# A change to a kernel

A Trainium2 kernel in raw Bass. Each change is traced through the code before it is run; then its result is given, and at the end why.

## The inputs

From the reference program:

~~~python
D_MODEL = 1024
BATCH = 1
SEQ = 256
DEPTH = 2
N_MIXERS = 2
N_MOBA = (DEPTH + 1) // 2
N_GDN = DEPTH // 2
MOBA_HEAD_DIM = 128
MOBA_HEADS = D_MODEL // MOBA_HEAD_DIM
MOBA_WIDTH = MOBA_HEADS * MOBA_HEAD_DIM
MOBA_BLOCK = 256
MOBA_TOP_K = 3
MOBA_Q_CHUNK = 64
MOBA_IN = 4 * MOBA_WIDTH
GDN_HEAD_DIM = 128
GDN_HEADS = D_MODEL // GDN_HEAD_DIM
GDN_WIDTH = GDN_HEADS * GDN_HEAD_DIM
GDN_CONV = 4
GDN_CHUNK = 64
GDN_IN = 4 * GDN_WIDTH + 2 * GDN_HEADS
DEEPNORM_ALPHA = (2.0 * DEPTH) ** 0.25
DEEPNORM_BETA = (8.0 * DEPTH) ** -0.25
LN_EPS = 1e-5
RMS_EPS = 1e-6
L2_EPS = 1e-6
ADA_INIT_SCALE = 0.1
NEG = -1e30
DEPTH_2 = 1
F32 = jnp.float32
EPS = 1e-6
MEM_LEN = 256
GRID_W = 64
CONV_W = 3
ML_HEADS = 4
ML_HEAD_DIM = 128
ML_WIDTH = ML_HEADS * ML_HEAD_DIM
ML_CHUNK = 64
NA_HEADS = 8
NA_HEAD_DIM = 64
NA_WIDTH = NA_HEADS * NA_HEAD_DIM
NA_WIN_ROWS_MAX = 8
NA_WIN_COLS = 16
XA_HEADS = 4
XA_HEAD_DIM = 128
XA_WIDTH = XA_HEADS * XA_HEAD_DIM
N_BRANCHES = 3
D_FF = 2816
def setup_inputs(seed=0):
    out = dict(first_inputs(seed))
    for name, value in second_inputs(seed + 1).items():
        if name != "x":
            out[name + "_2"] = value
    return out
def setup_inputs(seed=0):
    import zlib
    import numpy as np
    out = dict(_drawn_inputs(seed))
    spreads = {}
    factors = {'ln_g': 3.083,
     'gdn_norm_w': 25.836,
     'b_ml_igate_2': 64.0,
     'b_ml_conv_2': 21.582,
     'ml_norm_g_2': 19.131,
     'na_rpb_2': 28.637,
     'mem_norm_g_2': 8.0,
     'b_merge_gate_2': 8.0,
     'b_ffn_conv_2': 20.674,
     'ln_b': 4.091,
     'ffn_norm_g_2': 5.72}
    for name, (base, spread) in spreads.items():
        noise = np.random.default_rng([zlib.crc32(name.encode()), seed]).standard_normal(out[name].shape)
        drawn = base * np.exp(spread * noise) if base else spread * noise
        out[name] = __import__('jax').numpy.asarray(drawn.astype(out[name].dtype))
    for name, factor in factors.items():
        out[name] = (out[name] * factor).astype(out[name].dtype)
    return out
~~~

## The kernel

This version passes the check below. Parts that the changes do not touch are left out, as marked.

~~~python
from contextlib import ExitStack
import numpy as np
import concourse.bass as bass
from concourse import mybir
F32 = mybir.dt.float32
F32R = mybir.dt.float32r
ALU = mybir.AluOpType
ACT = mybir.ActivationFunctionType
X = mybir.AxisListType.X
P = 128
D = 1024
KT = D // P
S = 256
# ... lines 14 to 16 left out
LN_EPS = 1e-5
EPS = 1e-6
FF = 2816
# ... lines 20 to 28 stand in the diff
_n = 0
for _name, _count in STAGES:
# ... lines 31 to 36 stand in the diff
          ("merge_b", 24), ("ffn_norm", 8), ("ffn_conv", 66), ("ffn_conv_b", 22), ("final_norm", 8),
          ("a_log", 1), ("dt_bias", 1), ("b_ig", 1), ("b_fg", 1)]
PCOL = {}
# ... lines 40 to 45 left out
CCOL = {}
# ... lines 47 to 56 left out
def _program(nc, io, ctx):
    def sb(name, shape, dt=F32):
        return ctx.enter_context(nc.sbuf_tensor(name, shape, dt))
# ... lines 60 to 73 left out
    for kinds, order in turns.items():
        for kind in kinds:
            at = 0
# ... lines 77 to 80 left out
    def sem(name):
        name = shared.get(name, name)
        if name not in sems:
            sems[name] = ctx.enter_context(nc.semaphore(name))
# ... lines 85 to 91 stand in the diff
    in_lo = sb("in_lo", [P, FT, S], F32R)
    x_t = sb("x_t", [P, KT, S])
    proj = sb("proj", [P, 32, S])
    params = sb("params", [P, NPARAM])
    consts = sb("consts", [P, NCONST])
# ... lines 97 to 105 stand in the diff
    gcol = sb("gcol", [P, 2, 2, 8])
    gexp = sb("gexp", [P, 3, 8])
    mcol = sb("mcol", [P, 2, 2, ML_ROWS])
    small = sb("small", [P, 2, 16])
    work = sb("work", [P, 5 * 1024])
    memkv = sb("memkv", [P, 8, S])
    mem_vnat = sb("mem_vnat", [P, 2, 4 * P])
    ps = ctx.enter_context(nc.psum_tensor("ps", [P, 8, 512], F32))
# ... lines 114 to 119 stand in the diff
    lg = [area(2048, 2, S), area(2560, 2, S)]
    pt = area(3072, 2, S)
    gated = [area(3584, S), area(3840, S)]
    bias = [area(4096, 2, S), area(4608, 2, S)]
    cin = [area((S + 3) * u, S + 3) for u in range(GROUP)]
    fbuf = [area(2048 + 512 * u, 2, S) for u in range(2)]
# ... lines 126 to 136 left out
    ones = consts[:, CCOL["fw"]:CCOL["fw"] + P]
    def param(name, k=0, n=1, rows_=P):
        return params[0:rows_, PCOL[name] + k:PCOL[name] + k + n]
# ... lines 140 to 142 left out
    def half(bank, k):
        return ps[:, bank, k * S:(k + 1) * S]
# ... lines 145 to 151 stand in the diff
    @block.sync
    def _(sp):
        sp.dma_start(params[:], io["params"]).then_inc(sem("params_in"), 16)
        sp.dma_start(consts[:], io["consts"]).then_inc(sem("consts_in"), 16)
# ... lines 156 to 173 stand in the diff
    @block.tensor
    def _(pe):
        def project(name, a_hi, a_lo, first_in=0, width=S):
# ... lines 177 to 183 stand in the diff
                        for k in range(UNIT):
                            mm = pe.matmul(out, w[:, u, k * P:(k + 1) * P], a[:, first_in + k, :],
                                           start=(n == 0 and k == 0), stop=(n == 2 and k == UNIT - 1))
                    mm.then_inc(unit_done, 1)
        def split_mm(out, u, blocks, start, stop):
# ... lines 189 to 194 left out
        def sum_tiles(out, src, ready, name, tiles=KT):
# ... lines 196 to 199 left out
        def transposes(src, tiles, banks, name, per_bank=2):
            for t in range(tiles):
                bank = banks[(t // 2) % len(banks)]
                if t % 2 == 0 and t // 2 >= len(banks):
                    pe.wait_ge(*after(f"{name}_natural", t // 2 - len(banks) + 1))
                for c in range(2):
                    mm = pe.transpose(ps[:, bank, (t % 2) * S + c * P:(t % 2) * S + (c + 1) * P],
                                      src[:, t, c * P:(c + 1) * P], ident)
                if t % 2 == 1:
                    mm.then_inc(sem(f"{name}_turned"), 1)
        def attention(name, heads, q, k, v):
# ... lines 211 to 218 left out
            for h in range(heads):
# ... lines 220 to 232 left out
                for kt in range(2):
                    vh = v(h, kt)
                    m = vh.shape[-1]
# ... lines 236 to 251 stand in the diff
            if centred:
                sum_tiles(half(4, 0), x_t, f"{tag}_res", f"{tag}_sum")
# ... lines 254 to 268 left out
        for t in range(16):
# ... lines 270 to 272 left out
            pe.matmul(half(t % 4, 0), ones, gsq[:, t % 4, :], start=True, stop=True).then_inc(sem("gdn_sum"), 1)
# ... lines 274 to 394 left out
        for h in range(4):
            pe.wait_ge(*after("ml_hsq", h + 1))
            pe.matmul(half(h, 0), ones, gsq[:, h, :], start=True, stop=True).then_inc(sem("ml_hsum"), 1)
# ... lines 398 to 407 left out
        project("merge", in_hi, in_lo)
        pe.wait_ge(*after("in6m_lo", 4))
        pe.wait_ge(*after("na_out", 8))
        pe.wait_ge(*after("xa_out", 4))
        first = FIRST["branch"]
# ... lines 413 to 419 stand in the diff
                mm.then_inc(unit_done, 1)
        pe.wait_ge(*after("in7_lo", KT))
        project("w_out", in_hi, in_lo)
        norm_sums("ffn", False)
        pe.wait_ge(*after("in8_lo", KT))
        project("ffn_up", in_hi, in_lo)
        pe.wait_ge(*after("in9_lo", FT))
# ... lines 427 to 433 stand in the diff
                split_mm(ps[:, u // 3, 0:S], u % GROUP, blocks, u % 3 == 0, u % 3 == 2).then_inc(unit_done, 1)
        norm_sums("final", False)
    @block.scalar
    def _(act):
        act_in = [0]
        def link(ins):
# ... lines 440 to 462 stand in the diff
            return evac
        def split(tag, tiles, src, ready, ready_at, base=0):
            for k in range(tiles):
                act.wait_ge(*after(ready, ready_at(k)))
                act.copy(in_hi[:, base + k, :], src(k)).then_inc(sem(f"{tag}_hi"), 1)
        def squares(tag, src, ready=None):
            for k in range(KT):
                if ready:
                    act.wait_ge(*after(ready, k + 1))
                act.activation(sq[:, k, :], src[:, k, :], ACT.Square).then_inc(sem(f"{tag}_sq"), 1)
# ... lines 473 to 483 left out
        def gdn_out_root(act, h):
# ... lines 485 to 487 left out
            act.activation(rb[:, h % 4, :], half(h % 4, 0), ACT.Sqrt, bias=eps_col(EPS), scale=1.0 / P
                           ).then_inc(sem("gdn_rms"), 1)
        act.sem_inc(taken, GROUP)
# ... lines 491 to 503 stand in the diff
            for g in range(tiles // 2):
                act.wait_ge(*after(f"{name}_turned", g + 1))
                act.copy(dst[:, :, 2 * g * P:2 * (g + 1) * P].rearrange("p c (t d) -> p t c d", t=2),
                         ps[:, banks[g % len(banks)], :].rearrange("p (t c d) -> p t c d", t=2, c=2)
                         ).then_inc(sem(f"{name}_natural"), 1)
        def attention(name, heads, finish):
            for h in range(heads + 1):
# ... lines 511 to 519 left out
                if h < heads:
                    act.wait_ge(*after(f"{name}_turned_p", h + 1))
                    if h >= 1:
                        act.wait_ge(*after(f"{name}_pv", h))
# ... lines 524 to 535 stand in the diff
            root(tag, LN_EPS)
            for k in range(KT):
                act.wait_ge(*after(f"{tag}_scaled", k + 1))
                act.activation(x_t[:, k, :], sq[:, k, :], ACT.Identity, bias=param("ln_b", 8 * layer + k)
                               ).then_inc(sem(f"{tag}_x"), 1)
            if out_h:
                for k in range(KT):
                    act.wait_ge(*after(f"{tag}_x", k + 1))
                    act.activation(h_t[:, k, :], x_t[:, k, :], ACT.Identity, bias=mod[:, 1, k:k + 1],
                                   scale=mod[:, 1, 8 + k:9 + k]).then_inc(sem("h1"), 1)
        layer_norm("ln0", 0, True)
        split("in2", KT, lambda k: h_t[:, k, :], "h1", lambda k: k + 1)
        act.activation(gexp[0:8, 2, 0:1], param("a_log", 0, 1, 8), ACT.Exp).then_inc(sem("gdn_a"), 1)
# ... lines 549 to 554 left out
        def evac_conv(i, u):
            act.wait_ge(*after("conv_free", i * GROUP + (u + 1)))
            act.copy(cin[u][:, 3:3 + S], ps[:, u, 0:S])
            act.activation(proj[:, bass.ds(i * GROUP + u, 1), :], ps[:, u:u + 1, 0:S], ACT.Copy,
                           scale=params[:, bass.ds(i * GROUP + (PCOL["gdn_conv"] + 72 + u), 1)]).then_inc(taken, 1)
        project("gdn_in", evac_conv, groups=6)
        project("gdn_in", plain(proj), first_group=6, groups=2)
        act.wait_ge(taken, all_taken("gdn_in"))
# ... lines 563 to 567 left out
        act.copy(gcol[:].rearrange("p a b c -> p (a b c)"), ps[:, 6, 0:32]).then_inc(sem("gdn_col_done"), 1)
# ... lines 569 to 579 left out
        for g in range(4):
# ... lines 581 to 591 left out
            for m in range(2):
                h = 2 * g + m
                for c in range(2):
                    j = 2 * m + c
                    act.activation(kdg[:, j, :], ps[:, 2, j * P:(j + 1) * P], ACT.Copy,
                                   scale=gexp[:, c, h:h + 1]).then_inc(sem("gdn_kdg"), 1)
# ... lines 598 to 638 left out
        act.wait_ge(taken, all_taken("w_in"))
# ... lines 640 to 649 left out
        for h in range(4):
# ... lines 651 to 655 left out
            act.copy(flat(pt), ps[:, 6, :]).then_inc(sem("ml_pt"), 1)
            act.wait_ge(*after("ml_pv", h + 1))
            act.copy(proj[:, h, :], half(7, 0)).then_inc(sem("ml_h"), 1)
# ... lines 659 to 665 left out
        def high_of(name, base, h, rows_):
# ... lines 667 to 669 left out
            act.copy(in_hi[p0:p0 + rows_, base + t, :], ps[p0:p0 + rows_, 7, 0:S]).then_inc(sem(f"{name}_high"), 1)
# ... lines 671 to 673 left out
        def evac_gate(i, u):
            act.activation(proj[:, bass.ds(i * GROUP + u, 1), :], ps[:, u:u + 1, 0:S], ACT.Sigmoid,
                           bias=params[:, bass.ds(i * GROUP + (PCOL["merge_b"] + u), 1)]).then_inc(taken, 1)
        act.wait_ge(*after("in6m_lo", 4))
# ... lines 678 to 684 stand in the diff
        root("ffn", EPS)
        split("in8", KT, lambda k: h_t[:, k, :], "ffn_h", lambda k: k + 1)
        first = FIRST["ffn_up"]
        with act.Fori(0, COUNT["ffn_up"] // GROUP) as i:
            for m in range(2):
                act.wait_ge(unit_done, i * GROUP + (first + 2 * m + 1))
                act.wait_ge(*after("ffn_pair_free", i * 2 + (m + 1)))
                act.copy(cin[m][:, 1:1 + S], ps[:, 2 * m, 0:S]).then_inc(taken, 1)
# ... lines 693 to 702 stand in the diff
        split("in9", FT, lambda k: proj[:, k, :], "ffn_pair_free", lambda k: 2 + k + 1)
        first = FIRST["ffn_down"]
        for n in range(COUNT["ffn_down"]):
            if n % 3 == 2:
# ... lines 707 to 713 stand in the diff
    def _(dve):
        count = [0]
        def link(ins):
# ... lines 717 to 741 stand in the diff
                dve.tensor_tensor(in_lo[:, base + k, :], src(k), in_hi[:, base + k, :].bitcast(F32), ALU.subtract
                                  ).then_inc(sem(f"{tag}_lo"), 1)
        def h_tile(k):
            return h_t[:, k, :]
        for m in range(GROUP):
            link(dve.memset(cin[m], 0.0))
        link(dve.memset(small[:, 1, 14:15], EPS))
# ... lines 749 to 774 stand in the diff
                    dve.wait_ge(*after(f"{name}_scores", h + 1))
                    if h >= 2:
# ... lines 777 to 784 left out
                    for qt in range(2):
                        ins = dve.tensor_scalar(lg[h % 2][:, qt, :], lg[h % 2][:, qt, :], a[:, qt:qt + 1], None, ALU.mult)
                    ins.then_inc(sem(f"{name}_probs"), 1)
                if h >= 1:
                    finish(h - 1)
        def low_of(name, base, h, rows_):
# ... lines 791 to 793 left out
            dve.tensor_tensor(in_lo[p0:p0 + rows_, base + t, :], ps[p0:p0 + rows_, 7, 0:S],
                              in_hi[p0:p0 + rows_, base + t, :].bitcast(F32), ALU.subtract).then_inc(sem(f"{name}_out"), 1)
        def moba_logits(h):
            for qt in range(2):
                ins = dve.scalar_tensor_tensor(lg[h % 2][:, qt, :], half(4 + h % 2, qt), float(P) ** -0.5,
                                               strip("neg", qt), ALU.mult, ALU.add)
            ins.then_inc(sem("moba_logits"), 1)
        def moba_finish(h):
# ... lines 802 to 804 left out
            dve.tensor_tensor(gated[h % 2], half(7, 0), proj[:, 24 + h, :], ALU.mult).then_inc(sem("moba_out"), 1)
            dve.wait_ge(*after("in1_hi", h + 1))
            dve.tensor_tensor(in_lo[:, h, :], gated[h % 2], in_hi[:, h, :].bitcast(F32), ALU.subtract
# ... lines 808 to 815 stand in the diff
            for k in range(KT):
                dve.scalar_tensor_tensor(x_t[:, k, :], proj[:, k, :], mod[:, layer, 16 + k:17 + k], x_t[:, k, :],
                                         ALU.mult, ALU.add).then_inc(sem(f"{tag}_res"), 1)
            dve.wait_ge(*after(f"{tag}_sum", 1))
            link(dve.tensor_scalar(stat[:, 0, :], half(4, 0), 1.0 / D, None, ALU.mult))
# ... lines 821 to 825 left out
            for k in range(KT):
                dve.scalar_tensor_tensor(sq[:, k, :], x_t[:, k, :], param("ln_g", 8 * layer + k), stat[:, 1, :],
                                         ALU.mult, ALU.mult).then_inc(sem(f"{tag}_scaled"), 1)
        def rms(tag, src, dst, gain, done):
            dve.wait_ge(*after(f"{tag}_root", 1))
            link(dve.reciprocal(stat[:, 1, :], stat[:, 1, :]))
            for k in range(KT):
                dve.scalar_tensor_tensor(dst[:, k, :], src[:, k, :], param(gain, k), stat[:, 1, :],
                                         ALU.mult, ALU.mult).then_inc(sem(done), 1)
# ... lines 835 to 837 left out
        dve.tensor_scalar(x_t[:], x_t[:], ALPHA, None, ALU.mult).then_inc(sem("x_alpha"), 1)
        for m in range(GROUP):
            dve.memset(cin[m][:, 0:3], 0.0).then_inc(sem("edges"), 1)
# ... lines 841 to 847 left out
        for c in range(2):
            ins = dve.tensor_tensor_scan(rows[0:8, 2, c * P:(c + 1) * P], rows[0:8, 4, c * P:(c + 1) * P],
                                         rows[0:8, 0, c * P:(c + 1) * P], 0.0, ALU.add, ALU.add)
        ins.then_inc(sem("gdn_rows"), 1)
        def conv(i, u):
            first = FIRST["gdn_in"]
            dve.wait_ge(taken, i * GROUP + (GROUP + first + u + 1))
            tile = proj[:, bass.ds(i * GROUP + u, 1), :]
            for n, tap in enumerate((2, 1, 0)):
                if n:
                    dve.wait_ge(*after("conv_tap", i * 8 + (2 * u + n)))
                ins = dve.scalar_tensor_tensor(tile, cin[u][:, tap:tap + S].rearrange("p (a b) -> p a b", a=1),
                                               params[:, bass.ds(i * GROUP + (PCOL["gdn_conv"] + 24 * tap + u), 1)],
                                               tile, ALU.mult, ALU.add)
                ins.then_inc(sem("conv_tap") if n < 2 else sem("conv_free"), 1)
# ... lines 863 to 865 left out
        for t in range(16):
            dve.wait_ge(*after("gdn_len", t + 1))
            link(dve.reciprocal(rb[:, t % 4, :], rb[:, t % 4, :]))
            dve.scalar_tensor_tensor(proj[:, t, :], proj[:, t, :], float(P) ** -0.5 if t < 8 else 1.0, rb[:, t % 4, :],
                                     ALU.mult, ALU.mult).then_inc(sem("gdn_unit"), 1)
# ... lines 871 to 873 left out
        for g in range(4):
            dve.wait_ge(*after("gdn_bc", g + 1))
            dve.wait_ge(*after("gdn_qe", 2 * (g + 1)))
            for m in range(2):
# ... lines 878 to 881 left out
                for c in range(2):
                    ins = dve.tensor_scalar(dec[:, 2 * m + c, :], ps[:, m, c * P:(c + 1) * P], gcol[:, 0, c, h:h + 1],
# ... lines 884 to 941 left out
        for t in range(8):
            if t >= 4:
                dve.wait_ge(*after("ml_qk", t - 3))
            out, src = gsq[:, t % 4, :], proj[:, t, :]
# ... lines 946 to 954 left out
        for h in range(4):
            dve.wait_ge(*after("ml_scores", h + 1))
            for d in range(2):
                for qt in range(2):
                    r = h + 32 * d
                    ins = dve.tensor_scalar(eb[:, 2 * d + qt, :], half(5, d), mcol[:, 0, qt, r:r + 1], 0.0,
                                            ALU.subtract, ALU.min)
            ins.then_inc(sem("ml_diff"), 1)
# ... lines 963 to 978 left out
            for qt in range(2):
                link(dve.tensor_scalar(wsum[:, qt, :], eb[:, qt, :], den[:, qt:qt + 1], None, ALU.mult))
                dve.scalar_tensor_tensor(wsum[:, qt, :], eb[:, 2 + qt, :], den[:, 2 + qt:3 + qt], wsum[:, qt, :],
                                         ALU.mult, ALU.add).then_inc(sem("ml_w"), 1)
        dve.wait_ge(*after("ml_o", 1))
        for h in range(4):
# ... lines 985 to 988 left out
            dve.tensor_tensor(proj[:, h, :], proj[:, h, :], proj[:, 12 + h, :], ALU.mult).then_inc(sem("ml_rms"), 1)
        split("in6m", 4, lambda k: proj[:, k, :], base=8)
        def na_logits(h):
            dve.wait_ge(*after("na_bias", h + 1))
            dve.scalar_tensor_tensor(flat(lg[h % 2]), ps[:, 4 + h % 2, :], 64.0 ** -0.5, flat(bias[h % 2]),
                                     ALU.mult, ALU.add).then_inc(sem("na_logits"), 1)
# ... lines 995 to 1000 left out
        dve.wait_ge(taken, all_taken("merge"))
        first = FIRST["branch"]
        for n in range(COUNT["branch"]):
            b, u = divmod(n, GROUP)
            dve.wait_ge(unit_done, first + n + 1)
# ... lines 1006 to 1008 left out
            if b == 0:
                ins = dve.tensor_tensor(dst, gate, out, ALU.mult)
            else:
                ins = dve.tensor_tensor(gate, gate, out, ALU.mult)
            ins.then_inc(taken, 1)
            if b:
                dve.wait_ge(taken, all_taken("branch", n + 1))
# ... lines 1016 to 1022 stand in the diff
        for k in range(KT):
            dve.tensor_tensor(x_t[:, k, :], x_t[:, k, :], proj[:, k, :], ALU.add).then_inc(sem("ffn_res"), 1)
# ... lines 1025 to 1027 left out
        for m in range(2):
            dve.memset(cin[m][:, 0:1], 0.0).then_inc(sem("edges"), 1)
            dve.memset(cin[m][:, 1 + S:2 + S], 0.0).then_inc(sem("edges"), 1)
        dve.wait_ge(*after("edges", GROUP + 4))
        dve.sem_inc(sem("ffn_pair_free"), 2)
        first = FIRST["ffn_up"]
# ... lines 1034 to 1049 stand in the diff
                                  ).then_inc(sem("ffn_pair_free"), 1)
# ... lines 1051 to 1063 stand in the diff
            for m in range(2):
                pool.wait_ge(*after("gdn_qe", 2 * g + m + 1))
                ins = pool.tensor_tensor(qg[:, m, :], qg[:, m, :], proj[:, 2 * g + m, P:S], ALU.mult)
            ins.then_inc(sem("gdn_qg"), 1)
# ... lines 1068 to 1073 left out
            pool.sem_inc(sem("gdn_t"), 1)
            pool.wait_ge(*after("gdn_a0", g + 1))
            incl = consts[:, CCOL["bw"] + P:CCOL["bw"] + 2 * P].rearrange("p (a b) -> p a b", a=1).to_broadcast([P, 4, P])
            pool.tensor_tensor(aqk, aqk, incl, ALU.mult).then_inc(sem("gdn_aqk"), 1)
            pool.wait_ge(*after("gdn_lt", g + 1))
            for lv in range(LEVELS):
# ... lines 1080 to 1084 left out
                pool.tensor_tensor(ctm, lt, mask, ALU.mult).then_inc(sem("gdn_ct"), 1)
        pool.wait_ge(*after("in3_lo", KT))
        pool.dma_start(proj[:, 8:16, :], io["mem_t"]).then_inc(sem("mem_in"), 16)
# ... lines 1088 to 1094 left out
        for h in range(8):
            if h >= 2:
                pool.wait_ge(*after("na_logits", h - 1))
            pool.dma_start(bias[h % 2], io["na_bias"][h]).then_inc(sem("na_bias_in"), 16)
            pool.wait_ge(*after("na_bias_in", 16 * (h + 1)))
            mask = consts[:, CCOL["colmask"]:CCOL["colmask"] + S].rearrange("p (a b) -> p a b", a=1).to_broadcast([P, 2, S])
            pool.tensor_tensor(bias[h % 2], bias[h % 2], mask, ALU.add).then_inc(sem("na_bias"), 1)
def _constants():
    i, j = np.meshgrid(np.arange(P), np.arange(P), indexing="ij")
    one, zero = np.ones((P, P)), np.zeros((P, P))
    out = {
# ... lines 1106 to 1109 left out
        "level": np.hstack([(i // (2 * s) == j // (2 * s)) & ((i // s) % 2 == 0) & ((j // s) % 2 == 1)
                            for s in (2 ** n for n in range(LEVELS))]),
    }
    c, w = np.arange(64), 16
    start = np.clip(c - w // 2, 0, 64 - w)
# ... lines 1115 to 1124 stand in the diff
def _tiles(a):
    return np.ascontiguousarray(a.T.reshape(-1, P, S).transpose(1, 0, 2))
def _columns(v):
    return np.asarray(v).reshape(-1, P).T
# ... lines 1129 to 1133 left out
def kernel(**inputs):
    import concourse.bacc as bacc
    from concourse.bass_utils import run_bass_kernel_spmd
    t = {k: np.asarray(v) for k, v in inputs.items()}
# ... lines 1138 to 1159 stand in the diff
    gates = w_in[:, 2048:2064]
    wide = np.zeros((D, 2 * ML_ROWS), np.float32)
# ... lines 1162 to 1182 left out
    io = {n: nc.dram_tensor(f"in_{n}", v.shape, F32, kind="ExternalInput").ap() for n, v in a.items()}
    io["out"] = nc.dram_tensor("out_t", (P, KT, S), F32, kind="ExternalOutput").ap()
# ... lines 1185 to 1188 left out
~~~

## The check

Each version is built for the chip and then run in the instruction-level simulator with its race detector on. The run must end, and the outputs must be finite and agree with the reference within bounds. A version can fail by a data race, a semaphore race, a deadlock, NaN or inf, wrong values, a read of memory that it has not written, or a refusal by the build. The simulator fills memory that was never written with NaN and refuses most reads of bytes that still belong to an earlier tile.

## Change 1, to the kernel above

~~~diff
--- before.py
+++ after.py
@@ -20,9 +20,11 @@
 FT = FF // P
 UNIT = 8
 GROUP = 4
-RAW = 2
+PAIR = 2
+RAW = 4
+ADA = 48
 LEVELS = 7
-STAGES = [("ada0", 24), ("moba_in", 32), ("ada1", 24), ("moba_out", 8), ("gdn_in", 32), ("gdn_out", 8),
+STAGES = [("moba_in", 32), ("moba_out", 8), ("gdn_in", 32), ("gdn_out", 8),
           ("mem_kv", 8), ("w_in", 32), ("merge", 24), ("branch", 12), ("w_out", 8), ("ffn_up", 44),
           ("ffn_down", 24)]
 FIRST = {}
@@ -31,6 +33,8 @@
     FIRST[_name] = _n
     _n += _count
 UNITS = _n
+LOADED = {n: 16 + f + (32 if f else 0) for n, f in FIRST.items()}
+STRIDE = {n: 8 if n == "moba_in" else 4 for n in FIRST}
 COUNT = dict(STAGES)
 PARAMS = [("c", 8), ("ada_b", 48), ("ln_g", 16), ("ln_b", 16), ("gdn_conv", 96), ("gdn_norm", 1),
           ("ml_conv", 24), ("ml_conv_b", 8), ("ml_norm", 4), ("mix_norm", 8), ("mem_norm", 8),
@@ -85,7 +89,7 @@
         return sems[name]
     def after(name, n):
         return sem(name), n + start.get(name, 0)
-    raw = sb("raw", [P, RAW, GROUP * UNIT * P])
+    raw = sb("raw", [P, RAW, PAIR * UNIT * P])
     w_hi = sb("w_hi", [P, GROUP, UNIT * P], F32R)
     w_lo = sb("w_lo", [P, GROUP, UNIT * P], F32R)
     in_hi = sb("in_hi", [P, FT, S], F32R)
@@ -97,9 +101,6 @@
     gdn_wg = sb("gdn_wg", [P, KT, 16])
     ml_wg = sb("ml_wg", [P, KT, 2 * ML_ROWS])
     cs = sb("cs", [P, KT])
-    cs_hi = sb("cs_hi", [P, KT, 2], F32R)
-    cs_lo = sb("cs_lo", [P, KT, 2], F32R)
-    mod2 = sb("mod2", [P, 24, 2])
     mod = sb("mod", [P, 2, 24])
     stat = sb("stat", [P, 2, S])
     rows = sb("rows", [ML_ROWS, 6, S])
@@ -114,6 +115,7 @@
     def area(at, *shape, of=work):
         v = of[:, at:at + int(np.prod(shape))]
         return v.rearrange("p (a b) -> p a b", a=shape[0]) if len(shape) == 2 else v
+    acc = area(0, 4, D)
     sq = area(0, KT, S)
     h_t = area(2048, KT, S)
     vnat = area(0, 2, D)
@@ -145,7 +147,7 @@
     def flat(t):
         return t.rearrange("p a b -> p (a b)")
     loaded, hi_done, lo_done, unit_done, taken = (sem(n) for n in
-        ("group_loaded", "unit_hi", "unit_lo", "unit_multiplied", "bank_taken"))
+        ("pair_loaded", "unit_hi", "unit_lo", "unit_multiplied", "bank_taken"))
     def all_taken(name, n=None):
         return GROUP + FIRST[name] + (COUNT[name] if n is None else n)
     block = ctx.enter_context(nc.Block())
@@ -156,18 +158,39 @@
         sp.dma_start(x_t[:], io["x_t"]).then_inc(sem("x_in"), 16)
         sp.dma_start(gdn_wg[:], io["gdn_wg"]).then_inc(sem("gate_w_in"), 16)
         sp.dma_start(ml_wg[:], io["ml_wg"]).then_inc(sem("gate_w_in"), 16)
-        g = 0
-        for name, units in STAGES:
-            for j in range(units // GROUP):
-                if g >= RAW:
-                    sp.wait_ge(lo_done, GROUP * (g - RAW + 1))
-                sp.dma_start(raw[:, g % RAW, :], io[name][j]).then_inc(sem(f"slot_in{g % RAW}"), 16)
-                if g >= 1:
-                    sp.wait_ge(*after(f"slot_in{(g - 1) % RAW}", 16 * ((g - 1) // RAW + 1)))
-                    sp.sem_inc(loaded, 1)
-                g += 1
-        sp.wait_ge(*after(f"slot_in{(g - 1) % RAW}", 16 * ((g - 1) // RAW + 1)))
-        sp.sem_inc(loaded, 1)
+        def load(g, src, i=None):
+            at = 0 if i is None else i
+            if i is not None or g >= RAW:
+                sp.wait_ge(lo_done, at * RAW * PAIR + PAIR * (g - RAW + 1))
+            sp.dma_start(raw[:, g % RAW, :], src).then_inc(sem(f"slot_in{g % RAW}"), 16)
+            if i is not None or g >= 2:
+                sp.wait_ge(sem(f"slot_in{(g - 2) % RAW}"), at * 16 + 16 * ((g - 2) // RAW + 1))
+                sp.sem_inc(loaded, 1)
+        def load_stage(name, first, count):
+            g = LOADED[name] // PAIR + first
+            if count % RAW == 0 and g % RAW == 0 and count > RAW:
+                with sp.Fori(0, count // RAW) as i:
+                    for c in range(RAW):
+                        load(g + c, io[name][bass.ds(i * RAW + (first + c), 1)].rearrange("a p n -> (a p) n"), i)
+            else:
+                for c in range(count):
+                    load(g + c, io[name][first + c])
+        for g in range(8):
+            load(g, io["ada"][g])
+        with sp.Fori(0, 8) as i:
+            for c in range(RAW):
+                src, first = (io["moba_in"], c) if c < 2 else (io["ada"], 6 + c)
+                load(8 + c, src[bass.ds(i * 2 + first, 1)].rearrange("a p n -> (a p) n"), i)
+        for name, units in STAGES[1:]:
+            pairs = units // PAIR
+            head = -(LOADED[name] // PAIR) % RAW if pairs > 2 * RAW else 0
+            load_stage(name, 0, head)
+            load_stage(name, head, (pairs - head) // RAW * RAW)
+            done = head + (pairs - head) // RAW * RAW
+            load_stage(name, done, pairs - done)
+        for g in (138, 139):
+            sp.wait_ge(sem(f"slot_in{g % RAW}"), 16 * (g // RAW + 1))
+            sp.sem_inc(loaded, 1)
         sp.wait_ge(*after("final_done", KT))
         sp.dma_start(io["out"], proj[:, 0:KT, :]).then_inc(sem("out_stored"), 16)
         sp.wait_ge(*after("out_stored", 16))
@@ -177,7 +200,7 @@
             first = FIRST[name]
             with pe.Fori(0, COUNT[name] // GROUP) as i:
                 for u in range(GROUP):
-                    pe.wait_ge(lo_done, i * GROUP + (first + u + 1))
+                    pe.wait_ge(lo_done, i * STRIDE[name] + (LOADED[name] + u + 1))
                     pe.wait_ge(taken, i * GROUP + (first + u + 1))
                     out = ps[:, u, 0:width]
                     for n, (w, a) in enumerate(((w_hi, a_hi), (w_hi, a_lo), (w_lo, a_hi))):
@@ -236,16 +259,25 @@
                     p0 = 64 * (h % 2) if m == 64 else 0
                     mm = pe.matmul(ps[p0:p0 + m, 7, 0:S], vh, pt[:, kt, :], start=(kt == 0), stop=(kt == 1))
                 mm.then_inc(sem(f"{name}_pv"), 1)
-        pe.wait_ge(*after("cs_split", 2))
-        project("ada0", cs_hi, cs_lo, 0, 2)
+        def add_partitions(chunks, name):
+            for c in range(chunks):
+                for n in range(KT):
+                    mm = pe.matmul(ps[:, 7, c * KT + n:c * KT + n + 1], acc[:, c, n * P:(n + 1) * P], ones[:, 0:1],
+                                   start=True, stop=True)
+            mm.then_inc(sem(name), 1)
+        pe.wait_ge(*after("consts_in", 16))
+        pe.wait_ge(lo_done, 16)
+        add_partitions(2, "mod_first")
         pe.wait_ge(*after("in0_lo", KT))
         project("moba_in", in_hi, in_lo)
+        pe.wait_ge(lo_done, LOADED["moba_out"])
+        add_partitions(4, "mod_rest")
         pe.wait_ge(taken, all_taken("moba_in"))
-        transposes(proj[:, 16:24, :], 8, (4, 5, 6, 7), "moba_v")
+        transposes(proj[:, 16:24, :], 8, (4, 5, 6), "moba_v")
         pe.wait_ge(*after("moba_v_natural", 4))
+        pe.wait_ge(*after("mod_read", 1))
         attention("moba", 8, lambda h: proj[:, h, :], lambda h: proj[:, 8 + h, :],
                   lambda h, kt: vnat[:, kt, h * P:(h + 1) * P])
-        project("ada1", cs_hi, cs_lo, 0, 2)
         pe.wait_ge(*after("in1_lo", KT))
         project("moba_out", in_hi, in_lo)
         def norm_sums(tag, centred):
@@ -413,7 +445,7 @@
         for i in range(3):
             for u in range(GROUP):
                 n = first + GROUP * i + u
-                pe.wait_ge(lo_done, n + 1)
+                pe.wait_ge(lo_done, LOADED["branch"] + GROUP * i + u + 1)
                 pe.wait_ge(taken, n + 1)
                 for t in range(2):
                     mm = split_mm(half(u, t), u, [(4 * t + k, 8 + 4 * i + k) for k in range(4)], True, True)
@@ -427,7 +459,7 @@
         first = FIRST["ffn_down"]
         with pe.Fori(0, 2) as i:
             for u in range(12):
-                pe.wait_ge(lo_done, i * 12 + (first + u + 1))
+                pe.wait_ge(lo_done, i * 12 + (LOADED["ffn_down"] + u + 1))
                 if u % 3 == 0:
                     pe.wait_ge(taken, i * 4 + (first + u // 3 + 1))
                 blocks = [(b, 8 * (u % 3) + b) for b in range(UNIT if u % 3 < 2 else FT - 2 * UNIT)]
@@ -440,23 +472,28 @@
             act_in[0] += 1
             ins.then_inc(sem("act_chain"), 1)
             act.wait_ge(*after("act_chain", act_in[0]))
-        def high(n, u):
-            act.wait_ge(loaded, n // GROUP + 1)
-            if not isinstance(n, int) or n >= GROUP:
-                act.wait_ge(unit_done, n - (GROUP - 1))
-            slot = (n // GROUP) % RAW
-            act.copy(w_hi[:, u, :], raw[:, slot, u * UNIT * P:(u + 1) * UNIT * P]).then_inc(hi_done, 1)
-        def project(name, evac, per=1, first_group=0, groups=None):
+        def high_part(r, u, i=None, stride=0):
+            c = slice((r % PAIR) * UNIT * P, (r % PAIR + 1) * UNIT * P)
+            if i is None:
+                act.wait_ge(loaded, r // PAIR + 1)
+                src = raw[:, (r // PAIR) % RAW, c]
+            else:
+                act.wait_ge(loaded, i * (stride // PAIR) + (r // PAIR + 1))
+                slot = (i * (stride // PAIR) + r // PAIR) % RAW
+                src = raw[:, bass.ds(slot, 1), c].rearrange("p a b -> p (a b)")
+            act.copy(w_hi[:, u, :], src).then_inc(hi_done, 1)
+        def high(name, n):
+            if FIRST[name] + n >= GROUP:
+                act.wait_ge(unit_done, FIRST[name] + n - GROUP + 1)
+            high_part(LOADED[name] + n, n % GROUP)
+        def project(name, evac, first_group=0, groups=None):
             first = FIRST[name]
             groups = COUNT[name] // GROUP if groups is None else groups
             with act.Fori(first_group, first_group + groups) as i:
                 for u in range(GROUP):
                     act.wait_ge(unit_done, i * GROUP + (first + u + 1))
                     evac(i, u)
-                    act.wait_ge(loaded, i + (first // GROUP + 2))
-                    slot = (i + (first // GROUP + 1)) % RAW
-                    act.copy(w_hi[:, u, :], raw[:, bass.ds(slot, 1), u * UNIT * P:(u + 1) * UNIT * P]
-                             .rearrange("p a b -> p (a b)")).then_inc(hi_done, 1)
+                    high_part(LOADED[name] + STRIDE[name] + u, u, i, STRIDE[name])
         def plain(dst):
             def evac(i, u):
                 act.copy(dst[:, bass.ds(i * GROUP + u, 1), :], ps[:, u:u + 1, 0:S]).then_inc(taken, 1)
@@ -491,13 +528,8 @@
         act.wait_ge(*after("params_in", 16))
         act.activation(cs[:], param("c", 0, 8), ACT.Silu).then_inc(sem("cs_ready"), 1)
         act.wait_ge(*after("cs_ready", 1))
-        for r in range(2):
-            act.copy(cs_hi[:, :, r:r + 1], cs[:].rearrange("p (k a) -> p k a", a=1)).then_inc(sem("cs_high"), 1)
         for n in range(GROUP):
-            high(n, n)
-        def evac_mod(i, u):
-            act.copy(mod2[:, bass.ds(i * GROUP + u, 1), :], ps[:, u:u + 1, 0:2]).then_inc(taken, 1)
-        project("ada0", evac_mod)
+            high("moba_in", n)
         split("in0", KT, lambda k: h_t[:, k, :], "h0", lambda k: k + 1)
         project("moba_in", plain(proj))
         def natural(name, tiles, banks, dst):
@@ -524,12 +556,11 @@
                     act.copy(flat(pt), ps[:, 6, :]).then_inc(sem(f"{name}_pt"), 1)
         act.wait_ge(taken, all_taken("moba_in"))
         act.activation(proj[:, 24:32, :], proj[:, 24:32, :], ACT.Silu).then_inc(sem("moba_z"), 1)
-        natural("moba_v", 8, (4, 5, 6, 7), vnat)
+        natural("moba_v", 8, (4, 5, 6), vnat)
         def moba_finish(h):
             act.wait_ge(*after("moba_out", h + 1))
             act.copy(in_hi[:, h, :], gated[h % 2]).then_inc(sem("in1_hi"), 1)
         attention("moba", 8, moba_finish)
-        project("ada1", evac_mod)
         project("moba_out", plain(proj))
         def layer_norm(tag, layer, out_h):
             squares(tag, x_t, f"{tag}_centred")
@@ -678,7 +709,7 @@
         project("merge", evac_gate)
         act.wait_ge(taken, all_taken("merge"))
         for n in range(COUNT["branch"]):
-            high(FIRST["branch"] + n + GROUP, n % GROUP)
+            high("branch", n + GROUP)
         split("in7", KT, lambda k: h_t[:, k, :], "merged", lambda k: 9 + k // 2)
         project("w_out", plain(proj))
         squares("ffn", x_t, "ffn_res")
@@ -693,10 +724,7 @@
                 act.wait_ge(unit_done, i * GROUP + (first + 2 * m + 2))
                 act.copy(fbuf[m][:, 1, :], ps[:, 2 * m + 1, 0:S]).then_inc(taken, 1)
                 for u in (2 * m, 2 * m + 1):
-                    act.wait_ge(loaded, i + (first // GROUP + 2))
-                    slot = (i + (first // GROUP + 1)) % RAW
-                    act.copy(w_hi[:, u, :], raw[:, bass.ds(slot, 1), u * UNIT * P:(u + 1) * UNIT * P]
-                             .rearrange("p a b -> p (a b)")).then_inc(hi_done, 1)
+                    high_part(LOADED["ffn_up"] + GROUP + u, u, i, GROUP)
                 act.wait_ge(*after("ffn_conv", i * 6 + (3 * m + 3)))
                 act.activation(fbuf[m][:, 0, :], fbuf[m][:, 0, :], ACT.Gelu_apprx_tanh,
                                bias=params[:, bass.ds(i * 2 + (PCOL["ffn_conv_b"] + m), 1)]).then_inc(sem("ffn_gelu"), 1)
@@ -707,7 +735,7 @@
                 act.wait_ge(unit_done, first + n + 1)
                 act.copy(proj[:, 22 + n // 3, :], ps[:, (n // 3) % 4, 0:S]).then_inc(taken, 1)
             if first + n + GROUP < UNITS:
-                high(first + n + GROUP, n % GROUP)
+                high("ffn_down", n + GROUP)
         squares("final", x_t, "final_res")
         root("final", EPS)
     @block.vector
@@ -717,25 +745,27 @@
             count[0] += 1
             ins.then_inc(sem("dve_chain"), 1)
             dve.wait_ge(*after("dve_chain", count[0]))
-        def low_copy(u, slot):
-            src = raw[:, slot, u * UNIT * P:(u + 1) * UNIT * P]
-            if len(src.shape) == 3:
-                src = src.rearrange("p a b -> p (a b)")
+        def unit_at(r, i=None, stride=0):
+            c = slice((r % PAIR) * UNIT * P, (r % PAIR + 1) * UNIT * P)
+            if i is None:
+                return raw[:, (r // PAIR) % RAW, c]
+            slot = (i * (stride // PAIR) + r // PAIR) % RAW
+            return raw[:, bass.ds(slot, 1), c].rearrange("p a b -> p (a b)")
+        def low_part(src, u):
             dve.tensor_tensor(w_lo[:, u, :], src, w_hi[:, u, :].bitcast(F32), ALU.subtract).then_inc(lo_done, 1)
-        def low(n):
-            dve.wait_ge(hi_done, n + 1)
-            low_copy(n % GROUP, (n // GROUP) % RAW)
-        def low_in_loop(first, i, u):
-            dve.wait_ge(hi_done, i * GROUP + (first + u + GROUP + 1))
-            low_copy(u, bass.ds((i + (first // GROUP + 1)) % RAW, 1))
+        def low(name, n):
+            dve.wait_ge(hi_done, FIRST[name] + n + 1)
+            low_part(unit_at(LOADED[name] + n), n % GROUP)
+        def low_in_loop(name, i, u):
+            dve.wait_ge(hi_done, i * GROUP + (FIRST[name] + u + GROUP + 1))
+            low_part(unit_at(LOADED[name] + STRIDE[name] + u, i, STRIDE[name]), u)
         def project(name, before=None, first_group=0, groups=None):
-            first = FIRST[name]
             groups = COUNT[name] // GROUP if groups is None else groups
             with dve.Fori(first_group, first_group + groups) as i:
                 for u in range(GROUP):
                     if before:
                         before(i, u)
-                    low_in_loop(first, i, u)
+                    low_in_loop(name, i, u)
         def split(tag, tiles, src, base=0):
             for k in range(tiles):
                 dve.wait_ge(*after(f"{tag}_hi", k + 1))
@@ -749,26 +779,46 @@
         link(dve.memset(small[:, 1, 15:16], LN_EPS))
         dve.memset(rows[:], 0.0).then_inc(sem("rows_zero"), 1)
         dve.sem_inc(sem("conv_free"), GROUP)
-        dve.wait_ge(*after("cs_high", 2))
-        for r in range(2):
-            dve.tensor_tensor(cs_lo[:, :, r:r + 1], cs[:].rearrange("p (k a) -> p k a", a=1),
-                              cs_hi[:, :, r:r + 1].bitcast(F32), ALU.subtract).then_inc(sem("cs_split"), 1)
+        dve.wait_ge(*after("cs_ready", 1))
+        for t in range(16):
+            c, k = divmod(t, KT)
+            dve.wait_ge(loaded, t // PAIR + 1)
+            if k == 0:
+                ins = dve.tensor_scalar(acc[:, c, :], unit_at(t), cs[:, 0:1], None, ALU.mult)
+            else:
+                dve.wait_ge(lo_done, t)
+                ins = dve.scalar_tensor_tensor(acc[:, c, :], unit_at(t), cs[:, k:k + 1], acc[:, c, :],
+                                               ALU.mult, ALU.add)
+            ins.then_inc(lo_done, 1)
         for n in range(GROUP):
-            low(n)
-        def modulation(layer, name):
-            dve.wait_ge(taken, all_taken(name))
-            link(dve.tensor_tensor(mod[:, layer:layer + 1, :].rearrange("p a b -> p b a"), mod2[:, :, 0:1],
-                                   param("ada_b", 24 * layer, 24).rearrange("p (b a) -> p b a", a=1), ALU.add))
-            link(dve.tensor_scalar(mod[:, layer, 8:16], mod[:, layer, 8:16], 1.0, None, ALU.add))
-        project("ada0")
-        modulation(0, "ada0")
+            low("moba_in", n)
+        def modulation(at, chunks, name):
+            flat_mod, one_plus = mod[:].rearrange("p a b -> p (a b)"), KT if at == 0 else 4 * KT
+            dve.wait_ge(*after(name, 1))
+            link(dve.tensor_tensor(flat_mod[:, KT * at:KT * (at + chunks)], ps[:, 7, 0:KT * chunks],
+                                   param("ada_b", KT * at, KT * chunks), ALU.add))
+            scale = flat_mod[:, one_plus:one_plus + KT]
+            link(dve.tensor_scalar(scale, scale, 1.0, None, ALU.add))
+        modulation(0, 2, "mod_first")
         dve.wait_ge(*after("x_in", 16))
         for k in range(KT):
             dve.tensor_scalar(h_t[:, k, :], x_t[:, k, :], mod[:, 0, 8 + k:9 + k], mod[:, 0, k:k + 1], ALU.mult, ALU.add
                               ).then_inc(sem("h0"), 1)
         split("in0", KT, h_tile)
         dve.tensor_scalar(x_t[:], x_t[:], ALPHA, None, ALU.mult).then_inc(sem("x_alpha"), 1)
-        project("moba_in")
+        dve.wait_ge(*after("acc_zero", 1))
+        with dve.Fori(0, 8) as i:
+            for u in range(GROUP):
+                r = LOADED["moba_in"] + GROUP + u
+                dve.wait_ge(loaded, i * (8 // PAIR) + (r // PAIR + 1))
+                dve.wait_ge(lo_done, i * 8 + r)
+                a = acc[:, bass.ds(i // 2, 1), :].rearrange("p a b -> p (a b)")
+                dve.scalar_tensor_tensor(a, unit_at(r, i, 8), cs[:, bass.ds((i % 2) * GROUP + u, 1)], a,
+                                         ALU.mult, ALU.add).then_inc(lo_done, 1)
+            for u in range(GROUP):
+                low_in_loop("moba_in", i, u)
+        modulation(2, 4, "mod_rest")
+        dve.sem_inc(sem("mod_read"), 1)
         def attention(name, heads, logits, finish):
             for h in range(heads + 1):
                 if h < heads:
@@ -808,8 +858,6 @@
                               ).then_inc(sem("in1_lo"), 1)
         dve.wait_ge(*after("moba_z", 1))
         attention("moba", 8, moba_logits, moba_finish)
-        project("ada1")
-        modulation(1, "ada1")
         project("moba_out")
         def layer_norm(tag, layer, name):
             dve.wait_ge(taken, all_taken(name))
@@ -1016,7 +1064,7 @@
                 ins = dve.tensor_tensor(dst, dst, gate, ALU.add).then_inc(sem("merged"), 1)
             else:
                 dve.sem_inc(sem("merged"), 1)
-            low(first + n + GROUP)
+            low("branch", n + GROUP)
         split("in7", KT, h_tile)
         project("w_out")
         dve.wait_ge(taken, all_taken("w_out"))
@@ -1034,16 +1082,16 @@
         with dve.Fori(0, COUNT["ffn_up"] // GROUP) as i:
             for m in range(2):
                 dve.wait_ge(taken, i * GROUP + (GROUP + first + 2 * m + 1))
-                acc = fbuf[m][:, 0, :]
+                conved = fbuf[m][:, 0, :]
                 def tap(t):
                     return params[:, bass.ds(i * 2 + (PCOL["ffn_conv"] + FT * t + m), 1)]
-                dve.tensor_scalar(acc, cin[m][:, 0:S], tap(0), None, ALU.mult).then_inc(sem("ffn_conv"), 1)
+                dve.tensor_scalar(conved, cin[m][:, 0:S], tap(0), None, ALU.mult).then_inc(sem("ffn_conv"), 1)
                 for t in (1, 2):
                     dve.wait_ge(*after("ffn_conv", i * 6 + (3 * m + t)))
-                    dve.scalar_tensor_tensor(acc, cin[m][:, t:t + S], tap(t), acc, ALU.mult, ALU.add
+                    dve.scalar_tensor_tensor(conved, cin[m][:, t:t + S], tap(t), conved, ALU.mult, ALU.add
                                              ).then_inc(sem("ffn_conv"), 1)
                 for u in (2 * m, 2 * m + 1):
-                    low_in_loop(first, i, u)
+                    low_in_loop("ffn_up", i, u)
                 dve.wait_ge(*after("ffn_gelu", i * 2 + (m + 1)))
                 dve.wait_ge(taken, i * GROUP + (GROUP + first + 2 * m + 2))
                 dve.tensor_tensor(proj[:, bass.ds(i * 2 + m, 1), :], fbuf[m][:, 0:1, :], fbuf[m][:, 1:2, :], ALU.mult
@@ -1051,13 +1099,15 @@
         split("in9", FT, lambda k: proj[:, k, :])
         first = FIRST["ffn_down"]
         for n in range(COUNT["ffn_down"] - GROUP):
-            low(first + n + GROUP)
+            low("ffn_down", n + GROUP)
         for k in range(KT):
             dve.wait_ge(taken, GROUP + first + k + 1)
             dve.tensor_tensor(x_t[:, k, :], x_t[:, k, :], proj[:, 22 + k, :], ALU.add).then_inc(sem("final_res"), 1)
         rms("final", x_t, proj, "final_norm", "final_done")
     @block.gpsimd
     def _(pool):
+        pool.wait_ge(*after("in0_lo", KT))
+        pool.memset(acc[:], 0.0).then_inc(sem("acc_zero"), 1)
         pool.wait_ge(*after("consts_in", 16))
         pool.wait_ge(*after("gdn_unit", 16))
         for g in range(4):
@@ -1115,10 +1165,10 @@
     ok = (c[None, :] >= start[:, None]) & (c[None, :] < start[:, None] + w)
     out["colmask"] = np.tile(np.where(ok, 0.0, NEG), (2, 4))
     return np.ascontiguousarray(np.hstack([out[n] for n, _ in CONSTS]).astype(np.float32))
-def _groups(blocks):
+def _pairs(blocks):
     u = blocks.shape[0]
-    return np.ascontiguousarray(blocks.reshape(u // GROUP, GROUP * UNIT, P, P).transpose(0, 2, 1, 3)
-                                .reshape(u // GROUP, P, GROUP * UNIT * P))
+    return np.ascontiguousarray(blocks.reshape(u // PAIR, PAIR * UNIT, P, P).transpose(0, 2, 1, 3)
+                                .reshape(u // PAIR, P, PAIR * UNIT * P))
 def _by_output(w):
     n = w.shape[1] // P
     return w.reshape(KT, P, n, P).transpose(2, 0, 1, 3)
@@ -1138,22 +1188,24 @@
     a = {}
     w_in = t["w_in_2"][0]
     gdn = t["gdn_w_in"][0]
-    a["ada0"], a["ada1"] = (_groups(_by_output(t["ada_w"][n])) for n in range(2))
-    a["moba_in"] = _groups(_by_output(t["moba_w_in"][0]))
-    a["moba_out"] = _groups(_by_output(t["moba_w_out"][0]))
-    a["gdn_in"] = _groups(_by_output(gdn[:, :4096]))
-    a["gdn_out"] = _groups(_by_output(t["gdn_w_out"][0]))
-    a["mem_kv"] = _groups(_by_output(t["w_mem_kv_2"][0]))
-    a["w_in"] = _groups(_by_output(np.concatenate([w_in[:, :2048], w_in[:, 2064:4112]], 1)))
-    a["merge"] = _groups(_by_output(w_in[:, 4112:]))
-    a["branch"] = _groups(np.concatenate([
+    a["ada"] = np.ascontiguousarray(t["ada_w"].reshape(2, KT, P, 3, D).transpose(0, 3, 1, 2, 4)
+                                    .reshape(ADA // PAIR, PAIR, P, D).transpose(0, 2, 1, 3)
+                                    .reshape(ADA // PAIR, P, PAIR * D))
+    a["moba_in"] = _pairs(_by_output(t["moba_w_in"][0]))
+    a["moba_out"] = _pairs(_by_output(t["moba_w_out"][0]))
+    a["gdn_in"] = _pairs(_by_output(gdn[:, :4096]))
+    a["gdn_out"] = _pairs(_by_output(t["gdn_w_out"][0]))
+    a["mem_kv"] = _pairs(_by_output(t["w_mem_kv_2"][0]))
+    a["w_in"] = _pairs(_by_output(np.concatenate([w_in[:, :2048], w_in[:, 2064:4112]], 1)))
+    a["merge"] = _pairs(_by_output(w_in[:, 4112:]))
+    a["branch"] = _pairs(np.concatenate([
         t[n][0].reshape(4, P, 8, P).transpose(2, 0, 1, 3).reshape(4, 8, P, P)
         for n in ("w_br_ml_2", "w_br_na_2", "w_br_xa_2")]))
-    a["w_out"] = _groups(_by_output(t["w_out_2"][0]))
+    a["w_out"] = _pairs(_by_output(t["w_out_2"][0]))
     up = _by_output(t["w_ffn_up_2"][0])
-    a["ffn_up"] = _groups(np.stack([up[:FT], up[FT:]], 1).reshape(2 * FT, KT, P, P))
+    a["ffn_up"] = _pairs(np.stack([up[:FT], up[FT:]], 1).reshape(2 * FT, KT, P, P))
     down = t["w_ffn_down_2"][0].reshape(FT, P, KT, P).transpose(2, 0, 1, 3)
-    a["ffn_down"] = _groups(np.concatenate([down, np.zeros((KT, 2, P, P), np.float32)], 1).reshape(24, UNIT, P, P))
+    a["ffn_down"] = _pairs(np.concatenate([down, np.zeros((KT, 2, P, P), np.float32)], 1).reshape(24, UNIT, P, P))
     a["x_t"] = _tiles(t["x"][0])
     a["mem_t"] = _tiles(t["mem_2"][0])
     a["gdn_wg"] = np.ascontiguousarray(gdn[:, 4096:].reshape(KT, P, 16).transpose(1, 0, 2))
~~~

### Trace

1. Hunks in order.
- Constants: `PAIR = 2`, `RAW = 4`, `ADA = 48`. The ada stages leave `STAGES`; `LOADED` and `STRIDE` are new.
- `raw` becomes [P, 4, 2048]; `cs_hi`, `cs_lo` and `mod2` go; `acc = area(0, 4, D)` is added over `work` columns 0 to 4095.
- SP: `load`, `load_stage`, hardware loops, semaphores `slot_in0..3`, `loaded`.
- PE: `add_partitions` into bank 7, `mod_first`, `mod_rest`; value transposes use banks 4 to 6; waits are recounted on `lo_done`.
- ACT: `high_part`, `high`, `project`; `natural` on three banks.
- DVE: `unit_at`, `low_part`, sixteen ada products, `modulation`, a mixed moba loop, `mod_read`; ffn's `acc` becomes `conved`.
- Pool: memset of `acc`, `acc_zero`.
- Host: `_pairs`, `a["ada"]`.

2. Are the totals right? The stages sum to 32+8+32+8+8+32+24+12+8+44+24 = 232 units, plus 48 ada gives 280 units, 140 pairs. `LOADED`: moba_in 16, moba_out 80, gdn_in 88, gdn_out 120, mem_kv 128, w_in 136, merge 168, branch 192, w_out 204, ffn_up 212, ffn_down 256. The tail `for g in (138, 139)` is the last two pairs. `raw` holds 8192 floats per partition before and after, so SBUF does not grow.

3. Does SP load in that order? Pairs 0 to 7 are ada 0 to 7. Trip i of the mixed loop loads 8+4i and 9+4i from moba_in 2i, 2i+1 and 10+4i, 11+4i from ada 2i+8, 2i+9. The last trip reaches moba 15 and ada 23, both in range, at pairs 36 to 39. moba_out starts at 40 = 80/2. For ffn_up the first pair is 106, so head = 2 and the loop starts at 108 with 20 pairs; ffn_down starts at 128 with 12 pairs in a loop. Branch has 6 pairs: 4 static, then 2. A zero count fails `count > RAW` and gives an empty range. No gap appears.

4. Can a slot be overwritten early? `sp.wait_ge(lo_done, ... PAIR * (g - RAW + 1))`: g = 4 needs 2, the end of pair 0; g = 12 (i = 1) needs 8+10 = 18, the end of pair 8. ACT's read of a weight pair precedes it, since `low` waits `hi_done` before incrementing `lo_done`. Closed.

5. Is `loaded` truthful? At g it waits for slot (g-2)%4. For g = 8: slot 2, value 32, the second transfer there (pairs 2, 6). The next transfer on slot 2 is g = 10, not issued yet, so no other in-flight DMA can fill the count; the Trainium skill's DMA page warns about exactly that sharing. In loops the value grows by 16 per trip with one transfer per slot. The tail for 138 waits 560 = 35·16, and slot 2 receives 35 transfers.

6. Deadlock? `loaded` = k+1 needs g = k+2 issued, hence `lo_done` 2(k-1), the units through pair k-2. The consumer of pair k has finished those. First trip: ACT's high for raw 16 waits 9, needing g = 10 and `lo_done` 14; DVE's sixteen products supply it. Mixed trip 0: ada raw 20 needs `loaded` 11, so `lo_done` 18; the four initial `low` calls make 20. ACT raw 24 needs `loaded` 13, so `lo_done` 22, met by ada 20 to 23, which depend only on ACT's work before raw 24. Trip 7: raw 80 needs `loaded` 41, `lo_done` 78, met by ada through 79. No cycle.

7. Do ACT, DVE and PE agree on addresses? moba trip i: ACT and DVE both use r = 24+u with stride 8; slot (4i+12+u//2)%4 is 0 or 1, where SP put moba pairs 12+4i and 13+4i. PE waits `i * 8 + (16 + u + 1)`, after the unit for group i. At i = 7 the prefetch is raw 80 to 83, moba_out's first group, and `project("moba_out")` waits 81. ffn_up uses pair 108+2i on both sides. `low("branch", n + GROUP)` runs contiguously into w_out at 204. These agree.

8. The ada arithmetic. Host order is (layer, chunk, k), unit 8·(3·layer+chunk)+k. Products 0 to 15 fill `acc` chunks 0, 1. In the loop unit 16+4i+u gives chunk 2+i//2 and k = (i%2)·4+u, matching `bass.ds(i // 2, 1)` and the `cs` column. The transposing matmul with `ones[:, 0:1]` sums partitions into column 8c+n, which is `flat_mod`'s order. One-plus ranges are 8..15 and, for `at` = 2, 32..39, layer 1's scale. The builder's handling of `i // 2` is not printed; `%` on a loop index was used before, and nothing shown refuses this.

9. Same-engine hazards on `acc`: the Trainium skill says the VectorE drain does not make read-after-write safe, so waits are needed. `dve.wait_ge(lo_done, t)` covers the prologue; at t = 8 the chunk holds no earlier product. In the loop `i * 8 + r` at i = 0, u = 0 is 20, all earlier work. The cin memsets overlapping chunk 0 and the start of chunk 1 are linked.

10. Aliases in `work`. `h_t` covers 2048 to 4095, while the first products use 0 to 2047, so h0 is harmless to them. Pool's memset waits `in0_lo` KT; each lo waits its hi, so both readers of `h_t` are done, and DVE had already waited `mod_first`, so PE's read of `acc` is done. DVE's loop waits `acc_zero`. Next, `vnat` overwrites chunks 0, 1: ACT waits `moba_v_turned`, issued on PE after `mod_rest`; matmuls complete in program order. The first `lg` writes and the `gated` writes come from DVE after its `mod_rest` wait; `pt` follows `moba_turned_p`, behind the same PE work. Does PE read complete sums? It waits `lo_done` 80, past raw 79. Ordered.

11. PSUM bank 7. Each column matmul has start and stop and accumulates nothing, so `first_mm` clearing the bank's bits costs no data. `mod_rest` writes after DVE read `mod_first`, reached through `in0_lo`. Attention's bank 7 writes wait `mod_read`, incremented after linked operations completed. Transposes no longer touch bank 7; group 3 reuses bank 4 after `natural` 1, and ACT reads `banks[3 % 3]` = 4. No collision follows.

12. Operands and names. The column matmuls are plain F32, so the dropped two-column F32R copies are not missed. Pool writes only SBUF. DVE reads `params` after `cs_ready`, which follows ACT's `params_in` wait. `mod` layer 1 is written before `moba_out`, and ACT reads it behind `ln0_scaled`. Renaming to `conved` avoids making `acc` local to the vector function; left-out lines could reuse the name, and the semaphore sharing table is also left out, so neither is decided.

13. Weighing: no fault found in printed lines. The riskiest new access is the accumulation over `work` that aliases `h_t` and `vnat`, closed by `pool.wait_ge(*after("in0_lo", KT))`, `dve.wait_ge(*after("acc_zero", 1))` and `pe.wait_ge(lo_done, LOADED["moba_out"])`. What remains is builder support for the new loop expressions and unseen names. The forecast is a pass.

Verdict before the run: it passes the check (chance of passing: 83 in 100).

### Result

The version passed the check.

## Why change 1 passed

A near version failed with a data race:

~~~text
RaceCondition: Single-core race (core 0)
READ(work) without proper synchronization with prior op WRITE(work) which is DVE instruction #106, but this READ is only synchronized with DVE instructions through #102.
[cut]
~~~

From that version to this one:

~~~diff
--- before.py
+++ after.py
@@ -271,5 +271,5 @@
         pe.wait_ge(*after("in0_lo", KT))
         project("moba_in", in_hi, in_lo)
-        pe.wait_ge(lo_done, LOADED["moba_out"] - GROUP)
+        pe.wait_ge(lo_done, LOADED["moba_out"])
         add_partitions(4, "mod_rest")
         pe.wait_ge(taken, all_taken("moba_in"))
@@ -557,5 +557,5 @@
         act.wait_ge(taken, all_taken("moba_in"))
         act.activation(proj[:, 24:32, :], proj[:, 24:32, :], ACT.Silu).then_inc(sem("moba_z"), 1)
-        natural("moba_v", 8, (4, 5, 6, 7), vnat)
+        natural("moba_v", 8, (4, 5, 6), vnat)
         def moba_finish(h):
             act.wait_ge(*after("moba_out", h + 1))
~~~

PE reads `acc` in `add_partitions(4, "mod_rest")`, so all 32 later modulation products must be complete first. DVE counts these products and the weight remainders on one semaphore, `lo_done`. In trip i the four products take it from 20 + 8i to 24 + 8i, then four `low_in_loop` calls add four more. At i = 7 the products go from 76 to 80.

`pe.wait_ge(lo_done, LOADED["moba_out"])` waits for 80, exactly the end of the last product. The near version waited for `LOADED["moba_out"] - GROUP`, which is 76. That adds nothing: the last wait inside `project("moba_in")` is already 7·8 + 16 + 3 + 1 = 76. Products 76 to 79 still wrote `acc` chunk 3 with no order against the read.

The message fits: a READ of `work` covered only through DVE #102, against a write at #106, four later. It does not name the reader, but the four writes beyond #102 match the four products between 76 and 80, and no other engine has a printed read of `acc` at that point. The second differing line only changes which PSUM bank ACT reads for the last pair of value tiles. That is a separate mismatch with PE's banks 4 to 6 and no READ of `work`. The rule comes from the message and the code: a wait on a shared counter must reach the value of the last increment that covers the bytes read. The earlier alias with `h_t` holds through `pool.wait_ge(*after("in0_lo", KT))` and `dve.wait_ge(*after("acc_zero", 1))`; `vnat`, `lg`, `pt` and `gated` follow PE's `mod_rest` matmuls, as step 10 traces.

The trace in hindsight. The forecast was right. Step 10 decided it: "PE waits `lo_done` 80, past raw 79" is the very line the near version weakens, and step 6 had counted the ada units "through 79". Step 7 gives the PE wait whose last value, 76, shows why the project loop alone is not enough; the trace did not make that comparison. Step 8 left the builder's treatment of `i // 2` open and step 12 the left-out sharing table and reuse of names; the pass settles these for the simulator. The chip was not run.

To carry over. When two kinds of work increment one counter in turn, work out the value after the last write of the buffer being read and compare it with the reader's wait; the last wait of a preceding loop may stop one group short.
